# A change to a kernel

A Trainium2 kernel in Tile. Each change is traced through the code before it is run; then its result is given, and at the end why.

## The inputs

From the reference program:

~~~python
D_MODEL = 1024
BATCH = 1
SEQ = 1024
DEPTH = 1
N_META = 16
BLOCK = 128
WINDOW = 128
HEAD_DIM = 64
A_HEADS = D_MODEL // 256
A_V_DIM = 2 * HEAD_DIM
A_WIDTH = A_HEADS * A_V_DIM
B_HEADS = D_MODEL // 128
B_KV_HEADS = max(1, B_HEADS // 4)
B_GROUP = B_HEADS // B_KV_HEADS
B_WIDTH = B_HEADS * HEAD_DIM
D_FF = -(-8 * D_MODEL // (3 * 256)) * 256
EPS = 1e-6
QA_W = A_HEADS * 2 * HEAD_DIM
KA_W = A_HEADS * 2 * HEAD_DIM
VA_W = A_WIDTH
QB_W = B_WIDTH
KB_W = B_KV_HEADS * HEAD_DIM
VB_W = B_KV_HEADS * HEAD_DIM
GATE_W = D_MODEL
PROJ_W = QA_W + KA_W + VA_W + QB_W + KB_W + VB_W + 2 * GATE_W
kernel_name = "hybrid_diffattn_swa_gated_encoder"
_drawn_inputs = setup_inputs
def setup_inputs(seed: int = 0) -> dict:
    key = jax.random.key(seed)
    ks = jax.random.split(key, 20)
    def w(k, shape, fan_in):
        return jax.random.normal(k, shape, jnp.float32) * (fan_in ** -0.5)
    def gain(k, shape):
        return 1.0 + 0.02 * jax.random.normal(k, shape, jnp.float32)
    return {
        "x": jax.random.normal(ks[0], (BATCH, SEQ, D_MODEL), jnp.float32),
        "meta_tokens": jax.random.normal(ks[1], (N_META, D_MODEL), jnp.float32),
        "norm_mix": gain(ks[2], (DEPTH, D_MODEL)),
        "w_in": w(ks[3], (DEPTH, D_MODEL, PROJ_W), D_MODEL),
        "lambda_q1": 0.1 * jax.random.normal(ks[4], (DEPTH, HEAD_DIM), jnp.float32),
        "lambda_k1": 0.1 * jax.random.normal(ks[5], (DEPTH, HEAD_DIM), jnp.float32),
        "lambda_q2": 0.1 * jax.random.normal(ks[6], (DEPTH, HEAD_DIM), jnp.float32),
        "lambda_k2": 0.1 * jax.random.normal(ks[7], (DEPTH, HEAD_DIM), jnp.float32),
        "subln_gain": gain(ks[8], (DEPTH, A_V_DIM)),
        "sink_logits": 0.5 * jax.random.normal(ks[9], (DEPTH, B_HEADS), jnp.float32),
        "w_branch_a": w(ks[10], (DEPTH, A_WIDTH, D_MODEL), A_WIDTH),
        "w_branch_b": w(ks[11], (DEPTH, B_WIDTH, D_MODEL), B_WIDTH),
        "w_out": w(ks[12], (DEPTH, D_MODEL, D_MODEL), D_MODEL),
        "norm_ffn": gain(ks[13], (DEPTH, D_MODEL)),
        "w_ff_gate": w(ks[14], (DEPTH, D_MODEL, D_FF), D_MODEL),
        "w_ff_up": w(ks[15], (DEPTH, D_MODEL, D_FF), D_MODEL),
        "w_ff_down": w(ks[16], (DEPTH, D_FF, D_MODEL), D_FF),
        "norm_final": gain(ks[17], (D_MODEL,)),
    }
def setup_inputs(seed=0):
    import zlib
    import numpy as np
    out = dict(_drawn_inputs(seed))
    spreads = {}
    factors = {'norm_mix': 3.231,
     'lambda_k1': 3.904,
     'lambda_q2': 4.143,
     'subln_gain': 6.242,
     'sink_logits': 64.0,
     'norm_ffn': 3.974,
     'norm_final': 8.264}
    for name, (base, spread) in spreads.items():
        noise = np.random.default_rng([zlib.crc32(name.encode()), seed]).standard_normal(out[name].shape)
        drawn = base * np.exp(spread * noise) if base else spread * noise
        out[name] = __import__('jax').numpy.asarray(drawn.astype(out[name].dtype))
    for name, factor in factors.items():
        out[name] = (out[name] * factor).astype(out[name].dtype)
    return out
~~~

## The kernel

This version passes the check below. Parts that the changes do not touch are left out, as marked.

~~~python
from contextlib import ExitStack
from itertools import chain
import concourse.bass as bass
import concourse.tile as tile
from concourse import mybir
from concourse.masks import make_identity
from concourse._compat import with_exitstack
F32 = mybir.dt.float32
F32R = mybir.dt.float32r
BF16 = mybir.dt.bfloat16
I32 = mybir.dt.int32
AF = mybir.ActivationFunctionType
ALU = mybir.AluOpType
AX = mybir.AxisListType
PSUM = bass.MemoryType.PSUM
DRAM = bass.MemoryType.DRAM
P = 128
S = 1024
D = 1024
NM = 16
L = S + NM
DC = D // P
NT = S // P
HD = 64
AH = 4
BH = 8
BG = 2
FF = 2816
NF = FF // P
EPS = 1e-6
LAMBDA_INIT = 0.2
FAR = 1e32
SC = 5
N_WAIT = 3
PP2 = 2
COMBINE_POOL = (0, 1, 2, 3)
SLOTS = "sgsgsngsgsstntnt"
S_BUFS = (2, 2)
AT_BUFS = 2
G_BUFS = 2
GK_BUFS = 3
GR_BUFS = 5
GO_BUFS = 4
HOLD = 30
GT_BUFS = 4
WB_BUFS = 5
G_HEAD = 10
G_FIRST = 4
G_LAST = 4
QK_BUFS = 3
W_BUFS = 2
X_BUFS = 2
T_LAG = 1
V_AT = 2
E_STEPS = 1
OP_BUFS = 8
RING_RAW = 5
PAD = 96
P_BUFS = 7
S_TMP = 2
C_BUFS = 8
STAGGER = 3
NJ = NF // 2
SCHED = dict(schedule_with_timeline_sim=True)
C_QA, C_KA, C_VA, C_QB, C_KB, C_VB, C_GA, C_GB = 0, 512, 1024, 1536, 2048, 2176, 2304, 3328
@with_exitstack
def encoder_block(ctx: ExitStack, tc: tile.TileContext, x, meta, norm_mix, w_in, lq1, lk1, lq2, lk2,
# ... lines 68 to 73 left out
    def f32(ap):
        return ap.bitcast(F32)
    def pool(name, side="left", space=None, bufs=1):
        kw = {} if space is None else {"space": space}
        if space is not DRAM:
            kw["reuse_waits"] = "tile"
        cm = tc.tile_pool(name=name, bufs=bufs, side=side, **kw)
        p = cm.__enter__()
        return p, lambda: cm.__exit__(None, None, None)
# ... lines 83 to 85 left out
    def bank(p, tag, name, bufs):
        return p.tile([P, 512], F32, tag=tag, name=name, bufs=bufs)
    qa_d = [dram.tile([2, P, S], F32, name=f"qa_d{h}") for h in range(AH)]
    ka_d = [dram.tile([2, P, L], F32, name=f"ka_d{h}") for h in range(AH)]
    va_d = [dram.tile([P, 2, 9, P], F32, name=f"va_d{h}") for h in range(AH)]
    g_d = [dram.tile([P, S], F32, name=f"g_d{i}") for i in range(16)]
    ts_d = {p: dram.tile([P, 2, 4, 512], F32, name=f"ts_d{p}") for p in (5, 6, 7, 4)}
    ws_d = [dram.tile([P, 4, 4, P], F32, name=f"ws_d{k}") for k in range(8)]
    ya_d = [dram.tile([P, S], F32, name=f"ya_d{h}") for h in range(4)]
    yb_d = [dram.tile([2 * P, S], F32, name=f"yb_d{g}") for g in range(BG)]
    ident = const.tile([P, P], F32, name="ident")
    make_identity(nc, ident)
    ones = const.tile([P, 1], F32, name="ones")
    nc.gpsimd.memset(ones, 1.0)
    neg_half = const.tile([P, 4], F32, name="neg_half")
    nc.gpsimd.memset(neg_half, -0.5)
    def split(hi, lo, src, lo_eng):
        nc.scalar.activation(hi, src, AF.Copy)
        lo_eng.tensor_tensor(lo, src, f32(hi), ALU.subtract)
    def rstd_of(ss, n, parts, name):
        r = small.tile([P, 1], F32, tag="rstd", name=name)
        nc.gpsimd.tensor_scalar(r[:parts], ss, 1.0 / n, EPS, ALU.mult, ALU.add)
        nc.gpsimd.tensor_tensor(r[:parts], r[:parts], neg_half[:parts, 0:1], ALU.pow)
        return r
    def row(p, src, n, name):
        t = p.tile([P, n], F32, name=name, bufs=1)
        nc.sync.dma_start(t, src.broadcast_to([P, n]))
        return t
    def normed(p, src, parts, gain, name, tag="xn", bufs=2, on_pool=False):
        xn = p.tile([P, D], F32, tag=tag, name=f"xn_{name}", bufs=bufs)
        ss = small.tile([P, 1], F32, tag="ss", name=f"ss_{name}")
        nc.scalar.activation(xn[:parts], src, AF.Square, accum_out=ss[:parts])
        r = rstd_of(ss[:parts], D, parts, f"rstd_{name}")
        if on_pool:
            nc.gpsimd.tensor_scalar(xn[:parts], src, r[:parts], 1.0, ALU.mult, ALU.mult)
            nc.gpsimd.tensor_tensor(xn[:parts], xn[:parts], gain[:parts], ALU.mult)
        else:
            nc.vector.scalar_tensor_tensor(xn[:parts], src, r[:parts], gain[:parts], ALU.mult, ALU.mult)
        return xn
    def transposed(pp, xn, parts, hi, lo, at, name):
        for b in range(2):
            pt = pp(f"ptn_{name}_{b}").rearrange("p (c t) -> p c t", c=4)
            for c in range(4):
                k = 4 * b + c
                nc.tensor.transpose(pt[:, c, :parts], xn[:parts, k * P:(k + 1) * P], ident[:parts, :parts])
            h = hi[:, 4 * b:4 * b + 4, at:at + parts]
            nc.scalar.activation(h, pt[:, :, :parts], AF.Copy)
            nc.vector.tensor_tensor(lo[:, 4 * b:4 * b + 4, at:at + parts], pt[:, :, :parts], f32(h), ALU.subtract)
# ... lines 134 to 139 left out
    def pp_bank(name):
        return bank(psum1, "pp", name, 3 if psum1 is not psum2 else PP2)
    hT_hi = hpool.tile([P, DC, L], F32R, name="hT_hi")
    hT_lo = hpool.tile([P, DC, L], F32R, name="hT_lo")
    Q_CHUNKS = [(0, 512), (512, 512)]
    A_CHUNKS = [(0, 392), (392, 392), (784, 256)]
    KB_CHUNKS = [(0, 256), (256, 256), (512, 256), (768, 272)]
    QB_CHUNKS = [(0, 256), (256, 256), (512, 256), (768, 256)]
    K_CHUNKS = [(0, 384), (384, 384), (768, 272)]
    queue = []
    def prep(col, name, p=None, lo_eng=None):
        w = wpool.tile([P, DC, P], F32, tag="w", name=f"w_{name}", bufs=2)
# ... lines 152 to 156 left out
        if p:
            both = p.tile([P, 2, DC, P], F32R, tag="k0", name=f"wb_{name}", bufs=1)
            wh, wl = both[:, 0], both[:, 1]
        else:
            wh = wpool.tile([P, DC, P], F32R, tag="wh", name=f"wh_{name}", bufs=W_BUFS)
            wl = wpool.tile([P, DC, P], F32R, tag="wl", name=f"wl_{name}", bufs=W_BUFS)
# ... lines 163 to 173 left out
    def ensure(n):
        while order and len(prepped) < n:
            col = order.pop(0)
            prepped[col] = prep(col, f"c{col[0] if isinstance(col, tuple) else col}", lo_eng=nc.vector if col in on_vector else None)
    turning_v = []
    def project_steps(col, chunks, name, evac):
        wh, wl = prepped.pop(col)
        terms = [(wh, hT_hi), (wh, hT_lo), (wl, hT_hi)]
        for at, n in chunks:
            ps = pp_bank(f"pp_{name}_{at}")
            for c in range(DC):
                for i, (a, b) in enumerate(terms):
                    nc.tensor.matmul(ps[:, :n], a[:, c, :], b[:, c, at:at + n],
                                     start=(c == 0 and i == 0), stop=(c == DC - 1 and i == 2))
                if c == DC - 1:
                    evac(ps[:, :n], at, n)
                yield
    def project(col, chunks, name, evac):
        ensure(1)
        for i, _ in enumerate(project_steps(col, chunks, name, evac)):
            if i % DC == V_AT and turning_v:
                next(turning_v[0], None)
        ensure(W_BUFS - 1)
    def evac_split(scale, consume):
        def run(ps, at, n):
            st = stage.tile([P, 2, 512], F32R, tag="qk", name="qk_stage", bufs=QK_BUFS)
            hi, lo = st[:, 0, :n], st[:, 1, :n]
            if scale is None:
                nc.scalar.activation(hi, ps, AF.Copy)
                nc.vector.tensor_tensor(lo, ps, f32(hi), ALU.subtract)
            else:
                nc.scalar.activation(hi, ps, AF.Copy, scale=scale)
                nc.vector.scalar_tensor_tensor(lo, ps, scale, f32(hi), ALU.mult, ALU.subtract)
            consume(f32(st), at, n)
        return run
    def project_v(col, name, evac):
        vt = vtpool.tile([P, L + NM], F32, tag="vt", name=f"vt_{name}", bufs=1)
        project(col, K_CHUNKS, name, lambda ps, at, n: nc.scalar.copy(vt[:, at:at + n], ps))
        nc.vector.tensor_copy(vt[:, L:L + NM], vt[:, S:L])
        def turn():
            for b in range(3):
                nb = 4 if b < 2 else 1
                kp = P if b < 2 else 2 * NM
                pt = pp_bank(f"pv_{name}_{b}").rearrange("p (c t) -> p c t", c=4)
                for i in range(nb):
                    k = 4 * b + i
                    nc.tensor.transpose(pt[:kp, i, :], vt[:, k * P:k * P + kp], ident)
                evac(pt[:kp, :nb, :], 4 * b, nb, kp)
                yield
        turning_v[:] = [turn()]
    def flush_v():
        for g in turning_v:
            for _ in g:
                pass
    lowpool, close_low = pool("lowpool")
    for tag, size in (("k1", 2304), ("k0", 2080)):
        lowpool.tile([P, size], F32, tag=tag, name=f"{tag}_first", bufs=1)
    vtpool, close_vt = pool("vtpool")
    bpool, close_bpool = pool("bpool")
    kb = [(bpool if g else lowpool).tile([P, 2, NT, 144], F32R, tag=("k1", "kb")[g], name=f"kb{g}", bufs=1) for g in range(BG)]
    vb = [(bpool if g else vtpool).tile([P, 9, P], F32R, tag=("q1", "vb")[g], name=f"vb{g}", bufs=1) for g in range(BG)]
    mds = [bpool.tile([P, 4, P], F32, name=f"bmd{i}") for i in range(2)]
# ... lines 236 to 238 left out
    def kb_consume(st, at, n):
        b0, nb = at // P, n // P
        for g in range(BG):
            rows = slice(64 * g, 64 * g + 64)
            for hl in range(2):
                for var, dst in ((0, slice(64 * hl, 64 * hl + 64)), (1, slice(64 - 64 * hl, 128 - 64 * hl))):
                    nc.sync.dma_start(f32(kb[g])[dst, var, b0:b0 + nb, 0:P],
                                      st[rows, hl, :nb * P].rearrange("p (b k) -> p b k", k=P))
                    if n % P:
                        nc.sync.dma_start(f32(kb[g])[dst, var, :, P:144],
                                          st[rows, hl, nb * P:n].unsqueeze(1).broadcast_to([64, NT, NM]))
    def vb_evac(pt, k0, nb, kp):
        for g in range(BG):
            src = pt[:, :, 64 * g:64 * g + 64]
            hi = vb[g][:kp, k0:k0 + nb, 0:64]
            lo = vb[g][:kp, k0:k0 + nb, 64:128]
            nc.scalar.activation(hi, src, AF.Copy)
            nc.vector.tensor_tensor(lo, src, f32(hi), ALU.subtract)
    def new_qb(g):
        return bpool.tile([P, 4, S], F32R, tag="qb", name=f"qb{g}", bufs=1)
    def qb_steps(g, qb, jj):
        j = 2 * g + jj
        def consume(st, at, n):
            for par in range(2):
                for hl in range(2):
                    nc.sync.dma_start(f32(qb)[64 * hl:64 * hl + 64, 2 * jj + par, at:at + n],
                                      st[64 * par:64 * par + 64, hl, :n])
        return project_steps(C_QB + j * P, QB_CHUNKS if j < 2 else Q_CHUNKS, f"qb{j}", evac_split(qbs[:, j:j + 1], consume))
    def project_qb(g, qb):
        for jj in range(2):
            ensure(1)
            for _ in qb_steps(g, qb, jj):
                pass
            ensure(W_BUFS - 1)
    def attend_b(g, t, qb):
# ... lines 274 to 276 left out
        W = nb * 144
        j0 = b0 - t + 1
        tb = tbx[:, j0:j0 + nb, :].rearrange("p j k -> p (j k)")
        st = bpool.tile([P, 4, 432], F32, tag="bs", name=f"bs_{nm}", bufs=2)
        mn = small.tile([P, 4], F32, tag="bmn", name=f"bmn_{nm}")
        dn = small.tile([P, 4], F32, tag="bdn", name=f"bdn_{nm}")
        es = small.tile([P, 4], F32, tag="bes", name=f"bes_{nm}")
# ... lines 284 to 304 left out
        def finish():
            py = bank(psum1, "by", f"bpy_{nm}", 1)
            blocks = [(k, P, (k - b0) * 144) for k in range(b0, b1)] + [(8, P, (t - b0) * 144 + P)]
            for k, kp, o in blocks:
# ... lines 309 to 311 left out
                tr = bpool.tile([P, 2, 4, P], F32R, tag="btr", name=f"btr_{nm}_{k}", bufs=4)
# ... lines 313 to 315 left out
                for hl in range(2 if k < 8 else 1):
                    nc.tensor.matmul(py, vb[g][:kp, k, :], tr[:kp, hl].rearrange("p r t -> p (r t)"),
                                     start=(k == b0 and hl == 0), stop=(k == 8))
            y1 = bpool.tile([64, 512], F32, tag="by1", name=f"by1_{nm}", bufs=2)
            nc.scalar.copy(y1, py[64:128])
# ... lines 321 to 325 left out
    qbs = acon.tile([P, 4], F32, name="qbs")
# ... lines 327 to 329 left out
    gmix = bpool.tile([P, D], F32, tag="bys", name="gmix", bufs=1)
    xts, xns, done, early = {}, {}, [], []
    def load_x(t):
        xts[t] = bpool.tile([P, D], F32, tag="btr", name=f"x_{t}", bufs=4)
        if t < NT:
            nc.sync.dma_start(xts[t], x[t * P:(t + 1) * P, :])
        else:
            nc.sync.dma_start(xts[t][:NM], meta)
    def norm_x(t):
        parts = P if t < NT else NM
        i = len(done)
        done.append(t)
        p, tag, bufs = (vtpool, "vt", 1) if i % 3 == 2 else (bpool, "bs", 2)
        xns[t] = normed(p, xts.pop(t)[:parts], parts, gmix, f"a{t}", tag=tag, bufs=bufs)
    def turn_x(t):
        parts = P if t < NT else NM
        transposed(lambda name: bank(psum1, ("bt", "bs")[t % 2], name, 2), xns.pop(t), parts, hT_hi, hT_lo, t * P, f"a{t}")
    def advance(n):
        while n > 0 and early:
            g, left = early[0]
            next(g)
            n -= 1
            if left == 1:
                early.pop(0)
            else:
                early[0] = (g, left - 1)
    zeros = bpool.tile([P, 512], BF16, tag="by1", name="zeros", bufs=2)
# ... lines 357 to 369 left out
    zeros = bpool.tile([P, 512], BF16, tag="by1", name="zeros", bufs=2)
    nc.vector.tensor_scalar(zeros, xn0[:, 0:512], 0.0, None, ALU.mult)
    for _ in range(7):
        nc.tensor.matmul(idle, zeros[:, 0:P], zeros, start=True, stop=True)
# ... lines 374 to 410 left out
    dist = acon.tile([P, 1920], F32, name="dist")
    tbx = acon.tile([P, 3, 144], F32, name="tbx")
    for i in range(2):
        cols = slice(960 * i, 960 * i + 960)
        it = bpool.tile([P, 960], I32, tag="btr", name=f"it{i}", bufs=4)
        nc.gpsimd.iota(it, [[-1, 960]], base=896 - 960 * i, channel_multiplier=1)
        nc.vector.tensor_copy(dist[:, cols], it)
        neg = bpool.tile([P, 960], F32, tag="btr", name=f"neg{i}", bufs=4)
        nc.vector.tensor_scalar(neg, dist[:, cols], -1.0, None, ALU.mult)
        nc.vector.tensor_tensor(dist[:, cols], dist[:, cols], neg, ALU.max)
    far = bpool.tile([P, 384], F32, tag="btr", name="far", bufs=4)
    win = dist[:, 768:1152]
    nc.vector.tensor_scalar(far, win, 128.5, FAR, ALU.is_gt, ALU.mult)
    nc.vector.tensor_tensor(tbx[:, :, 0:P], win.rearrange("p (j k) -> p j k", j=3),
                            far.rearrange("p (j k) -> p j k", j=3), ALU.max)
    for j in range(3):
        nc.gpsimd.memset(tbx[:, j, P:144], 0.0 if j == 1 else FAR)
    far_a = acon.tile([P, 1], F32, name="far_a")
    nc.gpsimd.memset(far_a, 3e38)
    gsub = acon.tile([P, 1], F32, name="gsub")
    nc.sync.dma_start(gsub, subln.rearrange("o p -> p o"), allow_slow_non_contiguous=True)
    nc.vector.tensor_scalar(gsub, gsub, 1.0 - LAMBDA_INIT, None, ALU.mult)
    sinkb = acon.tile([P, BH], F32, name="sinkb")
    nc.sync.dma_start(sinkb, sink.broadcast_to([P, BH]))
    nsink = acon.tile([P, BH], F32, name="nsink")
    nc.vector.tensor_scalar(nsink, sinkb, -1.0, None, ALU.mult)
    neglam = acon.tile([P, 1], F32, name="neglam")
    lam_in = bpool.tile([P, 4, HD], F32, tag="by1", name="lam_in", bufs=2)
    for i, v in enumerate((lq1, lk1, lq2, lk2)):
        nc.sync.dma_start(lam_in[:, i, :], v.broadcast_to([P, HD]))
    lam_p = bpool.tile([P, 2, HD], F32, tag="bys", name="lam_p", bufs=1)
    nc.vector.tensor_tensor(lam_p, lam_in[:, 0::2, :], lam_in[:, 1::2, :], ALU.mult)
    lam_s = acon.tile([P, 2], F32, name="lam_s")
    nc.vector.tensor_reduce(lam_s, lam_p, AX.X, ALU.add)
    nc.scalar.activation(lam_s, lam_s, AF.Exp)
    nc.vector.tensor_scalar(neglam, lam_s[:, 1:2], lam_s[:, 0:1], LAMBDA_INIT, ALU.subtract, ALU.subtract)
    first_b = [attend_b(0, t, qb) for t in range(2)]
    project_v(C_VB, "vb", vb_evac)
    flush_v()
    def quad(hl, kh, half):
        return (hT_hi, hT_lo)[hl][:, 4 * kh:4 * kh + 4, half * 512:half * 512 + 512]
    tpool, close_tpool = pool("tpool", "right")
    def token_sums(c):
        tt = nc.gpsimd.tensor_tensor
        def new(name):
            return tpool.tile([P, 512], F32, tag="ta", name=f"ta{name}_{c}", bufs=3)
        def part(hl, kh, half):
            return f32(quad(hl, kh, half)[:, c])
        def keep(p, src):
            to = tpool.tile([P, 2, 512], F32R, tag="to", name=f"to{p}_{c}", bufs=2)
            split(to[:, 0], to[:, 1], src, nc.vector)
            nc.sync.dma_start(ts_d[p][:, :, c, :], f32(to))
        t1, low = new(1), new("l1")
        tt(t1, part(0, 0, 1), part(0, 0, 0), ALU.subtract)
        tt(low, part(1, 0, 1), part(1, 0, 0), ALU.subtract)
        tt(t1, t1, low, ALU.add)
        keep(5, t1)
        t3, t2 = new(3), new(2)
        tt(t3, part(0, 1, 1), part(0, 0, 1), ALU.subtract)
        tt(t2, part(1, 1, 1), part(1, 0, 1), ALU.subtract)
        tt(t3, t3, t2, ALU.add)
        keep(7, t3)
        tt(t2, t3, part(0, 0, 0), ALU.add)
        tt(t2, t2, part(1, 0, 0), ALU.add)
        keep(6, t2)
        t4 = new(4)
        tt(t4, part(0, 1, 0), t2, ALU.subtract)
        tt(t4, t4, part(1, 1, 0), ALU.add)
        keep(4, t4)
    def project_a(h):
        def q_consume(st, at, n):
            for m in range(2):
                nc.sync.dma_start(qa_d[h][m, :, at:at + n].rearrange("(a d) t -> d a t", a=2),
                                  st[64 * m:64 * m + 64, :, :n])
        def k_consume(st, at, n):
            for m in range(2):
                nc.sync.dma_start(ka_d[h][m, :, at:at + n].rearrange("(a d) t -> d a t", a=2),
                                  st[64 * m:64 * m + 64, :, :n])
        def va_evac(pt, k0, nb, kp):
            vs = stage.tile([P, 2, 4, P], F32R, tag="qk", name="va_stage", bufs=QK_BUFS)
            hi, lo = vs[:kp, 0, :nb, :], vs[:kp, 1, :nb, :]
            nc.scalar.activation(hi, pt, AF.Copy)
            nc.vector.tensor_tensor(lo, pt, f32(hi), ALU.subtract)
            nc.sync.dma_start(va_d[h][:kp, :, k0:k0 + nb, :], f32(vs)[:kp, :, :nb, :])
# ... lines 495 to 497 left out
    def units_b(g, qb, pending=(), extra=lambda t: None):
        pending = list(pending)
        for t in range(len(pending), NT):
            if len(pending) > 1:
                pending.pop(0)()
            pending.append(attend_b(g, t, qb))
            extra(t)
            if len(pending) > 1:
                pending.pop(0)()
        for p in pending:
            p()
    def load_sums(p, kh, half):
        for hl in range(2):
            nc.sync.dma_start(f32(quad(hl, kh, half)), ts_d[p][:, hl])
    G_ACT = {2: (1, 0), 5: (0, 1), 3: (1, 1), 1: (0, 0), 6: (1, 0), 7: (0, 1), 4: (1, 1)}
    G_OUT = {2: (0, 0), 5: (1, 1), 3: (0, 1), 1: (0, 0), 6: (0, 1), 7: (1, 1), 4: (1, 0)}
# ... lines 514 to 519 left out
    def g_weights(k, kh, c0, cn):
        at = (C_GB, C_GA)[k // 4] + k % 4 * 256 + c0
        return w_in[kh * 512:kh * 512 + 512, at:at + cn].rearrange("(c p) n -> p c n", p=P)
    raw_s = {}
    def load_s(n):
        k, c = n // 2, n % 2 * 2
        raw = raw_s[n] = tpool.tile([P, 2, 2, 256], F32, tag="to", name=f"gw_{k}_{c}", bufs=2)
        for kh in range(2):
            nc.sync.dma_start(raw[:, kh], g_weights(k, kh, 0, 256)[:, c:c + 2])
    def weight_sums(n):
        k, c = n // 2, n % 2 * 2
        raw, tt = raw_s.pop(n), nc.gpsimd.tensor_tensor
        a11, a21, a12, a22 = (raw[:, i, :, j * P:j * P + P] for i in range(2) for j in range(2))
        out = [tpool.tile([P, 2, 2, P], F32, tag="ta", name=f"gs{j}_{k}_{c}", bufs=3) for j in range(2)]
        s1, s2, s3, s4 = (x[:, i] for x in out for i in range(2))
        tt(s1, a21, a22, ALU.add)
        tt(s2, s1, a11, ALU.subtract)
        tt(s3, a11, a21, ALU.subtract)
        tt(s4, a12, s2, ALU.subtract)
        for j in range(2):
            nc.sync.dma_start(ws_d[k][:, 2 * j:2 * j + 2, c:c + 2], out[j])
    def g_place(p, k):
        row, half = G_OUT[p]
        return g_d[2 * k + row][:, half * 512:half * 512 + 512]
    def g_load(n, raw=None):
        p, k = order_g[n]
        if raw is None:
            raw = gpool.tile([P, 512], F32, tag="gr", name=f"gr{p}_{k}", bufs=GR_BUFS)
        raw = raw.rearrange("p (c n) -> p c n", n=P)
        nc.sync.dma_start(raw, ws_d[k][:, (5, 6, 7, 3).index(p)] if p in (5, 6, 7, 3) else
                          g_weights(k, *{2: (1, 0), 1: (0, 0), 4: (1, P)}[p], P))
        g_raw[p, k] = raw
    def g_split(n, op=None):
        p, k = order_g[n]
        if op is None:
            op = gpool.tile([P, 2, 4, P], F32R, tag="gop", name=f"gop{p}_{k}", bufs=GO_BUFS)
        split(op[:, 0], op[:, 1], g_raw.pop((p, k)), nc.gpsimd)
        g_ready[p, k] = op
        if p in (1, 6, 7):
            kept = g_kept[p, k] = gpool.tile([P, 512], F32, tag="gk", name=f"gk{p}_{k}", bufs=GK_BUFS)
            nc.sync.dma_start(kept, g_place(p, k))
    g_done = [0, 0]
    def g_ahead(n):
        for i, (what, far) in enumerate(((g_load, GR_BUFS - 1), (g_split, GO_BUFS - 1))):
            while g_done[i] < min(n + far, len(order_g)):
                what(g_done[i])
                g_done[i] += 1
    units_b(0, qb, first_b)
    for c in range(2):
        token_sums(c)
    project_a(0)
# ... lines 571 to 573 left out
    def load_k(h, m, k):
        nc.sync.dma_start(f32(k)[:, 0, :], ka_d[h][m])
        for hl in range(2):
            nc.sync.dma_start(f32(k)[64 - 64 * hl:128 - 64 * hl, 1, :], ka_d[h][m, 64 * hl:64 * hl + 64, :])
    def load_a1(h):
        q = [None, vtpool.tile([P, S], F32R, tag="q1", name=f"aq{h}_1", bufs=1)]
        k = [lowpool.tile([P, 2, L], F32R, tag=f"k{m}", name=f"ak{h}_{m}", bufs=1) for m in range(2)]
        nc.sync.dma_start(f32(q[1]), qa_d[h][1])
        load_k(h, 1, k[1])
        return q, k
    def load_a0(h, q, k):
        q[0] = apool.tile([P, S], F32R, tag="q0", name=f"aq{h}_0")
        nc.sync.dma_start(f32(q[0]), qa_d[h][0])
        if h:
            load_k(h, 0, k[0])
            return q, k, load_v(h)
        return q, k
    def load_v(h):
        v = apool.tile([P, 2, 9, P], F32R, tag="v", name=f"av{h}")
        nc.gpsimd.memset(f32(v)[:, 0, 8, :], 0.0)
        nc.sync.dma_start(f32(v)[:, :, 0:8, :], va_d[h][:, :, 0:8, :])
        nc.sync.dma_start(f32(v)[:2 * NM, 0, 8, :], va_d[h][:2 * NM, 0, 8, :])
        nc.sync.dma_start(f32(v)[2 * NM:3 * NM, 0, 8, :], va_d[h][:NM, 1, 8, :])
        return v
    order_pool = tc.manual_schedule(engines={mybir.EngineType.Pool})
    order_pool.__enter__()
    qb = new_qb(1)
    project_qb(1, qb)
# ... lines 602 to 605 left out
    def sums_of(t):
        for n in (2 * t, 2 * t + 1):
            weight_sums(n)
            if n < 14:
                load_s(n + 2)
# ... lines 611 to 613 left out
    s0s = [apool.tile([P, 9 * P], F32, name=f"as0_{i}") for i in range(2)]
    last_k0 = A_CHUNKS[-1][0]
    dist_m = apool.tile([P, NT, L - last_k0], F32, name="dist_m")
# ... lines 617 to 627 left out
    for k in range(0, 6, 2):
        ensure(1)
        wh, wl = prepped.pop((k, k + 1))
        for i in range(2):
            ps = pp_bank(f"pg2_{k + i}")
            for c in range(4):
                for j, (a, b) in enumerate(((wh, 0), (wh, 1), (wl, 0))):
                    nc.tensor.matmul(ps, a[:, 4 * i + c], quad(b, 1, 0)[:, c], start=(c == 0 and j == 0), stop=(c == 3 and j == 2))
            st = f32(stage.tile([P, 2, 512], F32R, tag="qk", name="gate_first", bufs=QK_BUFS))[:, 0]
            nc.scalar.copy(st, ps)
            nc.sync.dma_start(g_place(2, k + i), st)
        ensure(W_BUFS - 1)
    for n in range(2):
        g_load(n, tpool.tile([P, 512], F32, tag="ta", name=f"w_g{n}", bufs=3))
        g_split(n, tpool.tile([P, 2, 4, P], F32R, tag="to", name=f"w_gop{n}", bufs=2))
    g_load(2, tpool.tile([P, 512], F32, tag="ta", name="w_g2", bufs=3))
    g_done[:] = [3, 2]
    order_pool.__exit__(None, None, None)
    def gate_steps():
        for n, (p, k) in enumerate(order_g):
            g_ahead(n + 1)
            op, act = g_ready.pop((p, k)), G_ACT[p]
            if p in (2, 5, 1):
                g_bank[k] = pp_bank(f"pg{p}_{k}")
            ps = g_bank[k]
            for c in range(4):
                for i, (a, b) in enumerate(((0, 0), (0, 1), (1, 0))):
                    nc.tensor.matmul(ps, op[:, a, c], quad(b, *act)[:, c], start=(p in (2, 5, 1) and c == 0 and i == 0),
                                     stop=(p in (2, 3, 4) and c == 3 and i == 2), skip_group_check=True)
                if c == 3:
                    if p in (1, 6, 7):
                        st = g_kept.pop((p, k))
                        nc.vector.tensor_tensor(st, ps, st, ALU.add)
                    else:
                        st = gpool.tile([P, 512], F32, tag="g", name="gate_stage", bufs=G_BUFS)
# ... lines 663 to 672 left out
    close_wpool()
    gpool, close_gpool = pool("gpool", "right")
    g_ahead(0)
    ld = *ld, load_v(0)
    psum2, close_psum2 = pool("psum2", space=PSUM)
    psum1 = psum2
    apool2, close_apool2 = pool("apool2")
    apool3, close_apool3 = pool("apool3")
    def load_w(raw, o, src):
        nc.sync.dma_start(raw.rearrange("p (c n) -> p c n", n=P), src[:, o * P:(o + 1) * P].rearrange("(c p) n -> p c n", p=P))
    def branch_w(p, o, src, nme, raw=None):
        if raw is None:
            raw = raw_tile(f"wbr{nme}_{o}")[:, 0:512]
            load_w(raw, o, src)
        w = raw.rearrange("p (c n) -> p c n", n=P)
        wh = p.tile([P, 2, 4, P], F32R, tag="wh", name=f"wbh{nme}_{o}", bufs=WB_BUFS)
        split(wh[:, 0], wh[:, 1], w, nc.vector if nme == "a" and o >= 4 else nc.gpsimd)
        return wh
    def branch_mm(ps, w, src, tk):
        for j in range(4):
            for n, (a, b) in enumerate(((0, 0), (0, 1), (1, 0))):
                nc.tensor.matmul(ps, w[:, a, j, :], src(j, b, tk),
                                 start=(j == 0 and n == 0), stop=(j == 3 and n == 2))
    def scores_a(h, t, ld, s):
        slope = 2.0 ** -(2 * (h + 1))
        qs, ks, _ = ld
        nm = f"{h}_{t}"
        mn = small.tile([P, 2, 4], F32, tag="amn", name=f"amn_{nm}")
        dn = small.tile([P, 2], F32, tag="adn", name=f"adn_{nm}")
        u0 = 896 - t * P
        for m in (1, 0):
            s[m] = s0s[t % 2] if m == 0 else apool2.tile([P, L], F32, tag="s1", name=f"as1_{nm}", bufs=S_BUFS[1])
            low = far_a
            for i, (k0, n) in enumerate(A_CHUNKS):
                ps = bank(psum2, "sc", f"aps_{nm}_{m}_{k0}", SC)
                for vv in range(2):
                    nc.tensor.matmul(ps[:, :n], qs[m][:, t * P:(t + 1) * P], ks[m][:, vv, k0:k0 + n],
                                     start=(vv == 0), stop=(vv == 1))
                far_by = dist_m[:, t] if k0 == last_k0 else dist[:, u0 + k0:u0 + k0 + n]
                nc.vector.tensor_tensor_reduce(s[m][:, k0:k0 + n], ps[:, :n], far_by, slope, low,
                                               ALU.add, ALU.min, mn[:, m, i:i + 1])
                low = mn[:, m, i:i + 1]
                if i < 2:
                    yield
            nc.scalar.activation(s[m][:, 0:L], s[m][:, 0:L], AF.Exp, bias=low, scale=-1.0, accum_out=dn[:, m:m + 1])
            nc.vector.reciprocal(dn[:, m:m + 1], dn[:, m:m + 1])
            if m:
                (nc.gpsimd if t % 4 in COMBINE_POOL else nc.vector).tensor_scalar(
                    s[1][:, 0:L], s[1][:, 0:L], dn[:, 1:2], neglam, ALU.mult, ALU.mult)
            yield
        nc.vector.scalar_tensor_tensor(s[0][:, 0:L], s[0][:, 0:L], dn[:, 0:1], s[1][:, 0:L], ALU.mult, ALU.add)
        nc.vector.tensor_copy(s[0][:, L:L + 2 * NM].rearrange("p (a k) -> p a k", a=2),
                              s[0][:, S:L].unsqueeze(1).broadcast_to([P, 2, NM]))
# ... lines 726 to 739 left out
    def values_a(h, t, v, at_, py):
        cols = slice(t % 4 // 2 * 256, t % 4 // 2 * 256 + 256)
        for part in range(3):
            for k in range(3 * part, 3 * part + 3):
                kp = P
                for j, (a, b) in enumerate(((0, 0), (0, 1), (1, 0)) if k < 8 else ((0, 0),)):
                    nc.tensor.matmul(py[:, cols], v[:kp, a, k, :], at_[:kp, k, b, :],
                                     start=(k == 0 and j == 0), stop=(k == 8))
            yield
    def normed_a(h, c, py):
        nm = f"{h}_{c}"
        ysq = apool2.tile([P, 512], F32, tag="ysq", name=f"ysq_{nm}", bufs=1)
        nc.scalar.activation(ysq, py, AF.Square)
        yg = apool2.tile([P, 512], F32, tag="yg", name=f"yg_{nm}", bufs=2)
        nc.scalar.activation(yg, py, AF.Copy, scale=gsub)
# ... lines 755 to 758 left out
        f = small.tile([P, 4], F32, tag="af", name=f"af_{nm}", bufs=2)
        nc.vector.tensor_scalar(f, pst[:, 0:4], 1.0 / P, EPS, ALU.mult, ALU.add)
        nc.gpsimd.tensor_tensor(f, f, neg_half, ALU.pow)
        for _ in range(N_WAIT):
            yield
        pf = bank(psum2, "sc", f"apf_{nm}", SC)
        for i in range(4):
            nc.tensor.transpose(pf[:, i * P:(i + 1) * P], f[:, i:i + 1].broadcast_to([P, P]), ident)
        nc.vector.tensor_tensor(yg, yg, pf, ALU.mult)
        nc.sync.dma_start(ya_d[h][:, c * 512:c * 512 + 512], yg)
        yield
    n_gates = [4 * len(order_g) - HOLD]
    def fill(n):
        while n > 0 and n_gates[0] > 0:
            n, n_gates[0] = n - 1, n_gates[0] - 1
            next(gates, None)
    acc = [None]
    def turn(done):
        h, t, s, at_, v = done
        yield from transpose_a(h, t, s[0], at_)
    def later(done):
        h, t, s, at_, v = done
        if t % 4 == 1:
            acc[0] = bank(psum2, "acc", f"apy_{h}_{t}", 1)
        yield from values_a(h, t, v, at_, acc[0])
        if t % 4 == 3:
            yield from normed_a(h, t // 4, acc[0])
    order_pe = tc.manual_schedule(engines={mybir.EngineType.PE})
    order_pe.__enter__()
    tiles, turning, tail = [], iter(()), []
    def step_tail():
        while tail and next(tail[0], True):
            tail.pop(0)
    for n in range(AH * NT + T_LAG):
        scoring, turning = iter(()), iter(())
        if n < AH * NT:
            h, t = divmod(n, NT)
            if t == 0:
# ... lines 797 to 799 left out
            if t % 2 == 0:
                at_ = apool3.tile([P, 9, 2, 256], F32R, tag="at", name=f"at{h}_{t}", bufs=AT_BUFS)
            s = [None, None]
            tiles.append((h, t, s, at_, ld[2]))
            scoring = scores_a(h, t, ld, s)
            if n == AH * NT - 1:
                yb_raw = [lowpool.tile([P, 2, S], F32, tag=f"k{m}", name=f"yb_raw{m}", bufs=1) for m in (1, 0)]
        else:
            fill(G_LAST)
        if n >= T_LAG:
            turning = turn(tiles[n - T_LAG])
        for what in SLOTS:
            if what == "s":
                next(scoring, None)
            elif what == "t":
                next(turning, None)
            elif what == "n":
                step_tail()
            else:
                fill(1)
        for _ in scoring:
            pass
        if n == AH * NT - 1:
            for g in range(BG):
                nc.sync.dma_start(yb_raw[g], yb_d[g].rearrange("(j p) s -> p j s", p=P))
        for _ in turning:
            pass
        if n >= T_LAG and tiles[n - T_LAG][1] % 2:
            tail.append(later(tiles[n - T_LAG]))
    n_gates[0] += HOLD
    raw_w = []
    while tail:
        step_tail()
        fill(3)
        if g_done[0] == len(order_g) and not raw_w:
            raw_w += [gpool.tile([P, 512], F32, tag="gr", name=f"raw_w{o}", bufs=GR_BUFS) for o in range(2)]
            for o in range(2):
                load_w(raw_w[o], o, w_bb)
    order_pe.__exit__(None, None, None)
    close_apool3()
    close_apool2()
# ... lines 841 to 844 left out
    tb = [ypool.tile([P, 4, S], F32, name="tb"), *yb_raw]
    first_w = [branch_w(ypool, o, w_bb, "b", raw_w[o]) for o in range(2)]
    def tb_row(o, tk):
        return tb[0][:, o, tk] if o < 4 else tb[o // 2 - 1][:, o % 2, tk]
# ... lines 849 to 853 left out
    def ps_bank(name):
        return bank(psum3, "bank", name, 8)
    pad, close_pad = pool("pad", "right")
    pad.tile([P, PAD // 4], F32, name="pad")
    ring, close_ring = pool("ring", "right")
    def op_tile(name):
        return ring.tile([P, 2, 512], F32R, tag="op", name=name, bufs=OP_BUFS)
    def raw_tile(name):
        return ring.tile([P, 1024], F32, tag="raw", name=name, bufs=RING_RAW)
    wos = {}
    def prep_wo(q, c):
        w = raw_tile(f"wo_{q}_{c}")[:, 0:512]
        nc.sync.dma_start(w, w_o[c * P:(c + 1) * P, q * 512:q * 512 + 512])
        wos[q, c] = op_tile(f"woh_{q}_{c}")
        split(wos[q, c][:, 0], wos[q, c][:, 1], w, nc.gpsimd)
    ya0pool, close_ya0 = pool("ya0pool")
    ybpool, close_yb = pool("ybpool")
    yb_t = [ybpool.tile([P, 2, S], F32R, name=f"yb{j}") for j in range(4)]
# ... lines 872 to 875 left out
    def yb(j, b, tk):
        return yb_t[j][:, b, tk]
    ya_t, raw_ya = {}, {}
    def load_ya(half):
        for i in range(2):
            raw_ya[half, i] = raw_tile(f"raw_ya{half}_{i}")
            for k in range(2):
                nc.sync.dma_start(raw_ya[half, i][:, k * 512:k * 512 + 512], ya_d[2 * i + k][:, half * 512:half * 512 + 512])
    def split_ya(half, j, p):
        ya_t[half, j] = p.tile([P, 2, 512], F32R, name=f"ya{half}_{j}")
        split(ya_t[half, j][:, 0], ya_t[half, j][:, 1], raw_ya[half, j // 2][:, j % 2 * 512:j % 2 * 512 + 512], nc.vector)
    def ya(j, b, tk):
        return ya_t[tk.start // 512, j][:, b]
    def gated(i, o, half, w, src):
        tk = slice(half * 512, half * 512 + 512)
        gt = ypool.tile([P, 512], F32, tag="gt", name=f"gt_{i}_{o}_{half}", bufs=GT_BUFS)
        nc.sync.dma_start(gt, g_d[8 * i + o][:, tk])
        nc.scalar.activation(gt, gt, AF.Sigmoid)
        ps = ps_bank(f"ppa_{o}_{half}_{i}")
        branch_mm(ps, w, src, tk)
        return gt, ps, tk
    order_pe = tc.manual_schedule(engines={mybir.EngineType.PE})
    order_pe.__enter__()
    for o in range(DC):
        w = first_w[o] if o < 2 else branch_w(ypool, o, w_bb, "b")
        for half in range(2):
            gt, ps, tk = gated(0, o, half, w, yb)
            nc.vector.tensor_tensor(tb_row(o, tk), gt, ps, ALU.mult)
        if o in (1, 5):
            load_ya(o // 4)
# ... lines 906 to 912 left out
    mT = mpool.tile([P, DC, 2, S], F32R, name="mT")
    gffn = row(mpool, norm_ffn, D, "gffn")
    first_f = [mpool.tile([P, 1024], F32, name=f"first_f{i}") for i in range(2)]
    ws_a = {}
    order_a = [(o, h) for b in range(0, DC, 4) for h in range(2) for o in range(b, b + 4)]
    for n, (o, half) in enumerate(order_a):
        if o not in ws_a:
            ws_a[o] = branch_w(ypool, o, w_ba, "a")
        gt, ps, tk = gated(1, o, half, ws_a[o], ya)
        nc.vector.tensor_tensor(gt, gt, ps, ALU.mult)
        nc.gpsimd.tensor_tensor(gt, gt, tb_row(o, tk), ALU.add)
        split(mT[:, o, 0, tk], mT[:, o, 1, tk], gt, nc.vector)
# ... lines 925 to 932 left out
    def half_op(p, name):
        return p.tile([P, 2, 4, 512], F32R, name=name)
    def h2_tile(name):
        return h2pool.tile([P, D], F32, tag="h2", name=name, bufs=NT)
    b11, b21, b22 = (half_op(bops, n) for n in ("b11", "b21", "b22"))
    h2 = []
    for t in range(NT):
        h2.append(h2_tile(f"h2_{t}"))
        nc.sync.dma_start(h2[t], x[t * P:(t + 1) * P, :])
    h2_d = [dram.tile([P, D], F32, name=f"h2_d{t}") for t in range(NT)]
    def out_mm(ps, t, q, c):
        for n, (a, b) in enumerate(((0, 0), (0, 1), (1, 0))):
            nc.tensor.matmul(ps, mT[:, c, a, t * P:(t + 1) * P], wos[q, c][:, b],
                             start=(c == 0 and n == 0), stop=(c == DC - 1 and n == 2))
    def out_add(ps, t, q):
        cols = slice(q * 512, q * 512 + 512)
        nc.vector.tensor_tensor(h2[t][:, cols], h2[t][:, cols], ps, ALU.add)
    first, rest, order_pm = (1, 2), (6, 5, 7, 3, 4), (1, 2, 6, 5, 7, 3, 4)
    N_EARLY = 3
# ... lines 952 to 957 left out
    a_d = {p: [dram.tile([P, 512], F32, name=f"aop_{p}_{j}") for j in range(NJ)] for p in order_pm}
    ops, prepared, used, loaded, freed = {}, [0], [0], [0], [0]
    def prepare(limit=OP_BUFS):
        while prepared[0] < len(steps):
            kind, s = steps[prepared[0]]
            need = 1 if kind == "f" else 2
            if used[0] + need > limit or (kind == "d" and prepared[0] >= nf + loaded[0]):
                break
            used[0] += need
            ops[kind, s] = weights(s[2], s[0], s[1]) if kind == "f" else ops_pm(*s)
            prepared[0] += 1
        while prepared[0] >= nf and loaded[0] < min(len(steps) - nf, freed[0] + RING_RAW):
            load_d(*steps[nf + loaded[0]][1])
            loaded[0] += 1
    raws, temps, spools = {}, {}, []
    def load_unit(i, fp, ahead=None):
        src = (w_g, w_u)[i]
        if ahead is not None:
            w = ahead.rearrange("p (c n) -> p c n", n=P)
            nc.sync.dma_start(w, src[:, fp * 256:fp * 256 + P].rearrange("(c p) n -> p c n", p=P))
            raws[i, fp, 0], raws[i, fp, 1] = w[:, 0:4], w[:, 4:8]
            return
        for kh in range(2):
            w = raw_tile(f"wf{i}_{fp}_{kh}").rearrange("p (c n) -> p c n", n=256)
            nc.sync.dma_start(w, src[kh * 512:kh * 512 + 512, fp * 256:fp * 256 + 256].rearrange("(c p) n -> p c n", p=P))
            raws[i, fp, kh] = w
    def weights(i, fp, p):
        if (p == 1 and fp) or (p == 6 and fp < N_EARLY):
            load_unit(i, fp, raw_tile(f"wf{i}_{fp}") if p == 1 and fp < N_EARLY else None)
        nm = f"{i}_{fp}_{p}"
        tt = nc.vector.tensor_tensor
        a11, a12 = (raws[i, fp, kh][:, :, 0:P] for kh in range(2))
        a21, a22 = (raws[i, fp, kh][:, :, P:256] for kh in range(2)) if p not in first else (None, None)
        src = {1: a11, 2: a12, 6: a11, 7: a21, 3: a12, 4: a22}.get(p)
        if p == 6:
            s1 = temps[i, fp] = spools[0].tile([P, 4, P], F32, tag="s", name=f"s1_{nm}", bufs=S_TMP)
# ... lines 994 to 1004 left out
    def load_d(p, j):
        ra = raws_d[p, j] = raw_tile(f"ra_{p}_{j}")
        def block(row, col, out):
            r = (2 * j + row) * P
            nc.sync.dma_start(out, w_d[r:r + P, col * 512:col * 512 + 512])
        nc.sync.dma_start(ra[:, 0:512], a_d[p][j])
        if p == 1:
# ... lines 1012 to 1014 left out
            else:
                missing.append(lambda: block(0, 1, wt["c"][:, j]))
        elif p == 2:
            block(1, 0, wt["d"][:, j])
            block(1, 1, wt["b"][:, j])
    missing = []
    def ops_pm(p, j):
        nm = f"{p}_{j}"
        tt = nc.vector.tensor_tensor
        ra = raws_d.pop((p, j))
        left, tmp = ra[:, 0:512], ra[:, 512:]
        def later(*steps):
            late.extend(steps)
# ... lines 1028 to 1046 left out
        else:
            late.append(lambda: freed.__setitem__(0, freed[0] + 1))
        return oa, ob
    def four(t):
        return t.rearrange("p (c t) -> p c t", c=4)
    xns, sums_t, held = {}, {}, {}
    def norm_f(t):
        xn = raw_tile(f"xn_f{t}")
        ss = small.tile([P, 1], F32, tag="ss", name=f"ss_f{t}")
        nc.scalar.activation(xn, h2[t], AF.Square, accum_out=ss)
        r = rstd_of(ss, D, P, f"rstd_f{t}")
        nc.vector.scalar_tensor_tensor(xn, h2[t], r, gffn, ALU.mult, ALU.mult)
        nc.sync.dma_start(h2_d[t], h2[t])
        xns[t] = xn
    def turn_f(t):
        xn = xns.pop(t)
        half, u = divmod(t, 4)
        cols = slice(u * P, u * P + P)
        pts = []
        kept = None if half else h2_tile(f"kept_{u}")
        for b in range(2):
            pt = four(ps_bank(f"ptn_f{t}_{b}"))
            for c in range(4):
                k = 4 * b + c
                nc.tensor.transpose(pt[:, c, :], xn[:, k * P:(k + 1) * P], ident)
            pts.append(pt)
            if b or not half:
                op = b22 if half else (b11, b21)[b]
                nc.scalar.activation(op[:, 0, :, cols], pt, AF.Copy)
                nc.vector.tensor_tensor(op[:, 1, :, cols], pt, f32(op[:, 0, :, cols]), ALU.subtract)
            if not half:
                nc.scalar.copy(four(kept[:, b * 512:b * 512 + 512]), pt)
        if not half:
# ... lines 1080 to 1117 left out
    def p_tile(name):
        return pcopy.tile([P, 512], F32, tag="pc", name=name, bufs=P_BUFS)
    def c_tile(name):
        return cpools[0].tile([P, 512], F32, tag="c", name=name, bufs=C_BUFS) if cpools else p_tile(name)
    def split_t(u):
        cols = slice(u * P, u * P + P)
        for p in (6, 5, 7, 4):
            split(t_ops[p][:, 0, :, cols], t_ops[p][:, 1, :, cols], sums_t[u][p], nc.gpsimd if p == 4 else nc.vector)
# ... lines 1126 to 1139 left out
        def result(key, src, other=None):
            if i == 0:
                c = g[key] = c_tile(f"c_{nm}_{key}")
                if other is not None:
                    nc.vector.tensor_tensor(c, src, other, ALU.add)
                    src = c
                nc.scalar.activation(c, src, AF.Silu)
            else:
                if other is not None:
                    nc.vector.tensor_tensor(other, src, other, ALU.add)
                    src = other
                nc.vector.tensor_tensor(g[key], g[key], src, ALU.mult)
# ... lines 1152 to 1179 left out
    AFTER = {0: 5, 2: 6, 4: 7}
# ... lines 1181 to 1201 left out
    y = ypool.tile([P, NT, D], F32, name="y")
    wtpool, close_wt = pool("wtpool")
    wt.update({n: wtpool.tile([P, NJ, 512], F32, name=f"wd_{n}") for n in "abcde"})
    upool, close_u = pool("upool")
    nfin = upool.tile([P, D], F32, name="nfin")
# ... lines 1207 to 1211 left out
    BANKS = {1: 1, 6: 1, 7: 1, 4: 1, 2: 2, 5: 5, 3: 5}
    TARGET = {1: (0, 0), 2: (0, 0), 6: (0, 1), 3: (0, 1), 5: (1, 1), 7: (1, 1), 4: (1, 0)}
    LOADS = {2: (0, 0, 0), 6: (4, 0, 1), 5: (4, 1, 1), 3: (4, 1, 0)}
    def product_d(p, j, us_):
        oa, ob = ops["d", (p, j)]
        if BANKS[p] not in sets:
            sets[BANKS[p]] = [ps_bank(f"pd_{p}_{u}") for u in range(4)]
        ps = sets[BANKS[p]]
        for u in us_:
            for k, (a, b) in enumerate(((0, 0), (0, 1), (1, 0))):
                nc.tensor.matmul(ps[u], oa[:, a, u * P:(u + 1) * P], ob[:, b, :],
                                 start=(p in (1, 2, 5) and j == 0 and k == 0),
                                 stop=(p in (2, 3, 4) and j == NJ - 1 and k == 2), skip_group_check=True)
    def evict(p, u):
# ... lines 1226 to 1229 left out
        if p in (2, 3, 7, 4):
            if t not in sums:
                sums[t] = upool.tile([P, 2], F32, name=f"ss_o{t}")
            sq = upool.tile([P, 512], F32, tag="sq", name=f"sq_{t}_{col}", bufs=2)
# ... lines 1234 to 1244 left out
        o = upool.tile([P, D], F32, tag="o", name=f"o_{t}", bufs=2)
        r = small.tile([P, 1], F32, tag="rstd", name=f"rstd_o{t}")
# ... lines 1247 to 1255 left out
    def finish_last(t):
        ss = sums[t]
        r = small.tile([P, 1], F32, tag="rstd", name=f"rstd_o{t}")
        nc.gpsimd.tensor_scalar(r, ss[:, 0:1], ss[:, 1:2], 1.0 / D, ALU.add, ALU.mult)
        nc.gpsimd.tensor_tensor(r, r, neg_half[:, 0:1], ALU.pow)
        yield
        o = upool.tile([P, D], F32, tag="o", name=f"o_{t}", bufs=2)
        nc.vector.scalar_tensor_tensor(o[:, 0:512], y[:, t, 0:512], r, nfin[:, 0:512], ALU.mult, ALU.mult)
        nc.sync.dma_start(out[t * P:(t + 1) * P, 0:512], o[:, 0:512])
        nc.scalar.activation(o[:, 512:], y[:, t, 512:], AF.Copy, scale=r)
        nc.sync.dma_start(out[t * P:(t + 1) * P, 512:], o[:, 512:])
    def advance_all():
        for g in list(running):
            if next(g, True):
                running.remove(g)
# ... lines 1271 to 1310 left out
_INS = ['x', 'meta_tokens', 'norm_mix', 'w_in', 'lambda_q1', 'lambda_k1', 'lambda_q2', 'lambda_k2',
        'subln_gain', 'sink_logits', 'w_branch_a', 'w_branch_b', 'w_out', 'norm_ffn', 'w_ff_gate',
        'w_ff_up', 'w_ff_down', 'norm_final']
_OUTS = [((1, 1024, 1024), 'float32')]
def kernel(**inputs):
# ... lines 1316 to 1322 left out
    for name in _INS:
        a = _np.ascontiguousarray(inputs[name])
        arrays[f"in_{name}_dram"] = a
        args.append(nc.dram_tensor(f"in_{name}_dram", a.shape, _mybir.dt.from_np(a.dtype), kind="ExternalInput").ap())
    for i, (shape, dtype) in enumerate(_OUTS):
        dt = _mybir.dt.from_np(_np.dtype(dtype))
        args.append(nc.dram_tensor(f"out_{i}_dram", shape, dt, kind="ExternalOutput").ap())
# ... lines 1330 to 1335 left out
~~~

## The check

Each version is built for the chip and then run in the instruction-level simulator with its race detector on. The run must end, and the outputs must be finite and agree with the reference within bounds. A version can fail by a data race, a semaphore race, a deadlock, NaN or inf, wrong values, a read of memory that it has not written, or a refusal by the build. The simulator fills memory that was never written with NaN and refuses most reads of bytes that still belong to an earlier tile. Tile gives a tile its slot at its first write; tiles of one tag take their slots in the order in which the code first writes them, while other ready work may be reordered; a deadlock over slots is found when the kernel is built. The race detector takes semaphore waits and drains, with what follows from them, as order. Queue order serves between TensorE's matmuls and transposes, except in the row-tile case below; on another engine it does not order a compute instruction's write after an earlier compute instruction's read, whatever the distance. It also counts as data races, when nothing orders them, two engines on one PSUM bank and 32-partition quadrant, reads included; two matmuls from different row tiles of one tiling mode into one bank and quadrant; and two Pool instructions in which different Q7 cores both read or both write the same 16 partitions, the cores being counted from each operand's start partition. A wait on an engine's compute instruction covers its earlier compute instructions. Most reads of SBUF or PSUM bytes last written under another tensor's name are refused, padding included.

## Change 1, to the kernel above

~~~diff
--- before.py
+++ after.py
@@ -559,11 +559,19 @@
             kept = g_kept[p, k] = gpool.tile([P, 512], F32, tag="gk", name=f"gk{p}_{k}", bufs=GK_BUFS)
             nc.sync.dma_start(kept, g_place(p, k))
     g_done = [0, 0]
+    held_back = None
     def g_ahead(n):
         for i, (what, far) in enumerate(((g_load, GR_BUFS - 1), (g_split, GO_BUFS - 1))):
             while g_done[i] < min(n + far, len(order_g)):
-                what(g_done[i])
+                if i and held_back is not None:
+                    held_back.append(g_done[i])
+                else:
+                    what(g_done[i])
                 g_done[i] += 1
+    def let_go(n):
+        while n > 0 and held_back:
+            g_split(held_back.pop(0))
+            n -= 1
     units_b(0, qb, first_b)
     for c in range(2):
         token_sums(c)
@@ -673,6 +681,7 @@
     close_wpool()
     gpool, close_gpool = pool("gpool", "right")
     g_ahead(0)
+    held_back = []
     ld = *ld, load_v(0)
     psum2, close_psum2 = pool("psum2", space=PSUM)
     psum1 = psum2
@@ -693,6 +702,7 @@
             for n, (a, b) in enumerate(((0, 0), (0, 1), (1, 0))):
                 nc.tensor.matmul(ps, w[:, a, j, :], src(j, b, tk),
                                  start=(j == 0 and n == 0), stop=(j == 3 and n == 2))
+    behind_first, n_tile = [], [0]
     def scores_a(h, t, ld, s):
         slope = 2.0 ** -(2 * (h + 1))
         qs, ks, _ = ld
@@ -712,13 +722,22 @@
                 nc.vector.tensor_tensor_reduce(s[m][:, k0:k0 + n], ps[:, :n], far_by, slope, low,
                                                ALU.add, ALU.min, mn[:, m, i:i + 1])
                 low = mn[:, m, i:i + 1]
+                if i == 1 and behind_first:
+                    behind_first.pop(0)()
                 if i < 2:
                     yield
             nc.scalar.activation(s[m][:, 0:L], s[m][:, 0:L], AF.Exp, bias=low, scale=-1.0, accum_out=dn[:, m:m + 1])
-            nc.vector.reciprocal(dn[:, m:m + 1], dn[:, m:m + 1])
-            if m:
-                (nc.gpsimd if t % 4 in COMBINE_POOL else nc.vector).tensor_scalar(
-                    s[1][:, 0:L], s[1][:, 0:L], dn[:, 1:2], neglam, ALU.mult, ALU.mult)
+            def scaled():
+                nc.vector.reciprocal(dn[:, m:m + 1], dn[:, m:m + 1])
+                if m:
+                    (nc.gpsimd if t % 4 in COMBINE_POOL else nc.vector).tensor_scalar(
+                        s[1][:, 0:L], s[1][:, 0:L], dn[:, 1:2], neglam, ALU.mult, ALU.mult)
+            if m and n_tile[0] == 0:
+                behind_first.append(scaled)
+            else:
+                scaled()
+            if n_tile[0] == 0:
+                let_go(1)
             yield
         nc.vector.scalar_tensor_tensor(s[0][:, 0:L], s[0][:, 0:L], dn[:, 0:1], s[1][:, 0:L], ALU.mult, ALU.add)
         nc.vector.tensor_copy(s[0][:, L:L + 2 * NM].rearrange("p (a k) -> p a k", a=2),
@@ -790,6 +809,10 @@
         while tail and next(tail[0], True):
             tail.pop(0)
     for n in range(AH * NT + T_LAG):
+        n_tile[0] = n
+        if n == 0:
+            order_first = tc.manual_schedule(engines={mybir.EngineType.Activation, mybir.EngineType.DVE})
+            order_first.__enter__()
         scoring, turning = iter(()), iter(())
         if n < AH * NT:
             h, t = divmod(n, NT)
@@ -819,6 +842,10 @@
                 fill(1)
         for _ in scoring:
             pass
+        if n == 0:
+            let_go(9)
+            held_back = None
+            order_first.__exit__(None, None, None)
         if n == AH * NT - 1:
             for g in range(BG):
                 nc.sync.dma_start(yb_raw[g], yb_d[g].rearrange("(j p) s -> p j s", p=P))
~~~

### Trace

**1. The hunks.**
- a) `held_back = None`, a branch in `g_ahead`, and the new `let_go`. These move calls of `g_split` (tags `gop` and `gk`, engines Activation, Pool and the sync DMA queue).
- b) `held_back = []` after `g_ahead(0)`.
- c) `behind_first, n_tile = [], [0]`: Python lists.
- d) In `scores_a`, `behind_first.pop(0)()` at `i == 1`. The reciprocal of `dn[:, m:m + 1]` and the scaling of `s[1]` move into a nested `scaled()`, deferred when `m and n_tile[0] == 0`. `let_go(1)` follows.
- e) `n_tile[0] = n`, and a manual schedule over Activation and DVE for trip `n == 0`.
- f) After scoring of trip 0: `let_go(9)`, `held_back = None`, and the exit of the schedule.

No shape, index or buffer count is altered. No PSUM tag is touched.

**2. Names in hunks a, b and f.** Could `g_ahead` see a stale `held_back`? The name is a local of `encoder_block`, and the nested functions only read it, so they see the binding at call time. It is None during `g_ahead(0)`, a list until `let_go(9)`, and None afterwards. `held_back.append` and `pop` mutate the same list. The binding is sound.

**3. Can a gate need an operand that is still held?**
- `g_done[:] = [3, 2]` is set before. `g_ahead(0)` has limits 4 and 3, so load 3 and split 2 run, and operands 0, 1 and 2 exist.
- Gate product 0 calls `g_ahead(1)`: load 4 runs and index 3 is held. Product 1 calls `g_ahead(2)`: load 5 runs and index 4 is held.
- `SLOTS` has four "g" entries. Two of them come before the third "s", where the first `let_go(1)` stands.
- A product takes four chunks, so those two steps lie in product 0 if nothing was advanced earlier. Lines 797 to 799, where an extra fill may stand, are left out. With four more steps the count is six, still inside product 1, whose operand exists.
- The third "s" releases index 3. The rest goes at `let_go(9)`, which loops while the list is not empty.

On the printed lines no missing key follows. What the omitted lines add cannot be settled.

**4. Slots in `gop`, `gk` and `gr`.** Loads 3, 4 and 5 take three of five `gr` slots. Split 2 takes one of four `gop` slots, and 3 and 4 take two more. None of these needs a slot freed by a later instruction of trip 0. The order of splits stays 2, 3, 4, as popped from the front. No cycle shows here.

**5. Trip 0 of `scores_a`, with `h = 0` and `t = 0`.** `for m in (1, 0):` starts with m = 1.
- First "s": chunk 0 and a yield. Second "s": chunk 1. `behind_first` is empty, so nothing is popped; a yield follows.
- Third "s": chunk 2, then Exp over `s[1]` with `accum_out=dn[:, 1:2]`. That writes column 1 of `dn`, the first write to this tile.
- `m and n_tile[0] == 0` is true, so `behind_first.append(scaled)` runs and no instruction of `scaled` is emitted. `let_go(1)` runs, then a yield.

Column 0 of `dn` has no writer so far.

**6. When is `scaled` called, and with which `m`?**
- The fourth "s" resumes the generator, and the loop takes m = 0. Chunk 0 is emitted, then a yield.
- The fifth "s" emits chunk 1 with i = 1. `behind_first` holds one entry, so `behind_first.pop(0)()` runs the body now.
- `def scaled():` takes no parameter. It refers to `m` of the enclosing generator, a variable and not a value stored at the `def`. Such a name is looked up when the body runs, and at that moment it is 0.

**7. Does any line bind the old value?** A default argument `m=m` or a bound call would close this. The printed line is `def scaled():`, and the append passes the bare function. `dn` and `s` are not rebound within this generator, so those are the right objects; only `m` has changed. The suspicion stays open and leads to instructions.

**8. What the deferred call emits.** It emits `nc.vector.reciprocal(dn[:, 0:1], dn[:, 0:1])`. `if m:` is false, so the scaling of `s[1]` is not emitted.

Apart from this deferred reciprocal itself, the sole writers of `dn[:, 0:1]` in this trip are the Exp of m = 0, which stands after chunk 2 and so later in the code, and its own reciprocal. `dn` is a fresh tile, `adn_0_0`, with only column 1 written. It is also the first tile of tag `adn` among the printed lines, so its slot holds no earlier value under its name.

The DVE reads four bytes per partition that this tile has not written: the simulator's NaN fill, or bytes of an earlier tile.

**9. Could scheduling put the Exp first?** The reciprocal precedes the m = 0 Exp in program order, and both touch column 0. Tile's recorded dependence therefore holds the Exp's write behind the reciprocal. The manual schedule of hunk e also keeps the DVE and Activation orders as written. No schedule supplies the data.

**10. What would follow if the run went on.** The Exp of m = 0 overwrites column 0, and the `else` branch calls `scaled()` properly for m = 0. Column 1 is never inverted, and `s[1]` never gets its `dn[:, 1:2]` and `neglam` factors. The line `scalar_tensor_tensor(s[0][:, 0:L], ..., s[1][:, 0:L], ALU.mult, ALU.add)` would then add raw exponentials for the first tile of head 0. That would be a value error, met later than step 8.

**11. Other hunks, briefly.** For n ≥ 1 `scaled()` runs at once with the current `m`, so those trips are as before. All operands are legal: DVE and Activation on SBUF or PSUM, Pool on SBUF only. In the manual schedule, Activation's Exp needs the DVE's `low` from chunk 2, which stands earlier in the code. The DVE's reciprocal for m = 0 needs that Exp and stands later. The printed pairs make no cycle. Parts of `gate_steps` are left out.

**12. Weighing.** The late lookup of `m` is certain on every schedule. It yields a DVE read of `dn[:, 0:1]` before any write in tile 0. The missing scaling of `s[1]` would come second, as wrong values. A NaN report is another face of the same read. A build deadlock from the new manual order is only possible, through unprinted lines. The forecast is a failure on the read of unwritten memory.

Verdict before the run: it reads memory that it has not written, or goes out of bounds (chance of passing: 3 in 100).

### Result

The version read memory that it had not written, or went out of bounds.

~~~text
RuntimeError: Attempt to read data for sbuf tensor adn_0_0_3916 (id: 438) accessed memory that's uninitialized
~~~

## Trying a fix

Steps 6 to 8 found this: the refused tensor, adn_0_0_3916 (id 438), is tile `adn_0_0`, whose column 0 the deferred `scaled()` reads too early. The repair must bind `m` at the `def`, leaving the deferral itself in place.

~~~diff
--- before.py
+++ after.py
@@ -728,5 +728,5 @@
                     yield
             nc.scalar.activation(s[m][:, 0:L], s[m][:, 0:L], AF.Exp, bias=low, scale=-1.0, accum_out=dn[:, m:m + 1])
-            def scaled():
+            def scaled(m=m):
                 nc.vector.reciprocal(dn[:, m:m + 1], dn[:, m:m + 1])
                 if m:
~~~

With m = 1 bound, the deferred call inverts `dn[:, 1:2]`, already written by the first Exp, and scales `s[1]` before the combining line reads it. Calls without an argument stay valid. The remaining risk is the manual order of Activation and DVE in trip 0, together with held splits and left-out fills: a missing operand or a slot deadlock could have been hidden. On the printed counts, operand 3 is released in time, so passing is likely. Chance of passing: 88 in 100.

The patched version passed the check.

The run confirms the cause and shows no second fault in this check; the patched version was not run on a chip. `def scaled(m=m):` cures the fault: the call names the column that is ready and scales `s[1]` again. Nothing is given up, since the deferral, the held splits and the manual schedule all stay. No run tested those hunks one by one. The repair need not sit at the `def`: by the code, storing a bound call in `behind_first`, as step 7 notes, would do as well.

## Why change 1 failed

The rule comes from the code (Python): a nested function looks up an enclosing variable when it is called, while a default argument is fixed at the `def`. Before the change the reciprocal stood directly after its own Exp in the same pass of the loop, which protected it.

A chip would be harmed too, by the code: column 0 is overwritten later, but column 1 is never inverted and `s[1]` stays unscaled, so the first tile of head 0 would be wrong (not run).

The trace in hindsight. The forecast of the trace was right. Steps 6 and 8 decided it, and both hold. One detail of step 3 is incomplete: `let_go(1)` stands inside the loop over `m`, so it runs again at the sixth "s", and an index still held then goes there and not at `let_go(9)`; the forecast does not rest on it.

Step 3 left lines 797 to 799 open, and step 11 parts of `gate_steps`. The first run reached the simulator, so no missing key in `g_ready` had stopped the tracing of the code and the build had found no deadlock. That settles these doubts and the one of step 12, and it corrects the text of the try: neither a missing operand nor a slot deadlock could have been hidden behind the refused read. The wrong values of step 10 have the same cause, and the patched version does not have them.

To carry over. When a change defers code by storing a nested function, check which enclosing variables, loop variables among them, are rebound before it is called, and whether the bytes it then names have been written by that point.
